# A change to a kernel

A Trainium2 kernel in Tile. Each change is traced through the code before it is run; then its result is given, and at the end why.

## The inputs

From the reference program:

~~~python
D_MODEL = 2048
BATCH = 1
SEQ = 512
DEPTH = 1
D_MIX = D_MODEL
CHUNK = 128
SGU_GROUPS = 8
SGU_DIM = (D_MIX // 2) // SGU_GROUPS
SGU_WIDTH = SGU_GROUPS * SGU_DIM
HEAD_DIM = 64
N_Q_HEADS = (D_MIX // 2) // HEAD_DIM
N_KV_HEADS = 2
WINDOW = 128
ATTN_WIDTH = N_Q_HEADS * HEAD_DIM
KV_WIDTH = N_KV_HEADS * HEAD_DIM
IN_WIDTH = 2 * SGU_WIDTH + ATTN_WIDTH + 2 * KV_WIDTH
PEER_HEADS = 8
N_KEYS = 128
N_EXPERTS = N_KEYS * N_KEYS
PEER_TOPK = 16
D_QUERY = 256
EXPERT_BLOCK = 128
EPS = 1e-6
kernel_name = "hybrid_gmlp_swa_sink_peer_block"
_first_inputs = setup_inputs
_narrow_inputs = setup_inputs
_drawn_inputs = setup_inputs
def setup_inputs(seed: int = 0) -> dict:
    key = jax.random.key(seed)
    ks = jax.random.split(key, 16)
    L = DEPTH
    def nrm(k, shape, scale):
        return jax.random.normal(k, shape, jnp.float32) * scale
    return {
        "x": nrm(ks[0], (BATCH, SEQ, D_MODEL), 1.0),
        "norm1_g": 1.0 + nrm(ks[1], (L, D_MODEL), 0.01),
        "w_in": nrm(ks[2], (L, D_MODEL, IN_WIDTH), D_MODEL ** -0.5),
        "sgu_ln_g": 1.0 + nrm(ks[3], (L, SGU_GROUPS, SGU_DIM), 0.01),
        "sgu_ln_b": nrm(ks[4], (L, SGU_GROUPS, SGU_DIM), 0.01),
        "w_spatial": nrm(ks[5], (L, SGU_GROUPS, CHUNK, CHUNK), CHUNK ** -0.5),
        "b_spatial": 1.0 + nrm(ks[6], (L, SGU_GROUPS, CHUNK), 0.01),
        "attn_sinks": nrm(ks[7], (L, N_Q_HEADS), 0.5),
        "w_out": nrm(ks[8], (L, D_MIX, D_MODEL), D_MIX ** -0.5),
        "norm2_g": 1.0 + nrm(ks[9], (L, D_MODEL), 0.01),
        "w_query": nrm(ks[10], (L, D_MODEL, PEER_HEADS * D_QUERY), D_MODEL ** -0.5),
        "sub_keys": nrm(ks[11], (L, 2, N_KEYS, D_QUERY // 2), (D_QUERY // 2) ** -0.5),
        "expert_down": nrm(ks[12], (L, N_EXPERTS, D_MODEL), D_MODEL ** -0.5),
        "expert_up": nrm(ks[13], (L, N_EXPERTS, D_MODEL), PEER_HEADS ** -0.5),
        "norm_f_g": 1.0 + nrm(ks[14], (D_MODEL,), 0.01),
    }
def setup_inputs(seed=0):
    import zlib
    import numpy as np
    out = dict(_first_inputs(seed))
    spreads = {}
    factors = {}
    for name, (base, spread) in spreads.items():
        noise = np.random.default_rng([zlib.crc32(name.encode()), seed]).standard_normal(out[name].shape)
        drawn = base * np.exp(spread * noise) if base else spread * noise
        out[name] = __import__('jax').numpy.asarray(drawn.astype(out[name].dtype))
    for name, factor in factors.items():
        out[name] = (out[name] * factor).astype(out[name].dtype)
    return out
def setup_inputs(seed=0):
    out = dict(_narrow_inputs(seed))
    wider = {'norm1_g': 4.32,
     'sgu_ln_g': 7.29,
     'sgu_ln_b': 7.58,
     'b_spatial': 5.83,
     'attn_sinks': 11.51,
     'norm2_g': 3.79,
     'norm_f_g': 6.27}
    for name, times in wider.items():
        mean = out[name].mean()
        out[name] = (mean + times * (out[name] - mean)).astype(out[name].dtype)
    return out
def setup_inputs(seed=0):
    import zlib
    import numpy as np
    out = dict(_drawn_inputs(seed))
    spreads = {}
    factors = {}
    for name, (base, spread) in spreads.items():
        noise = np.random.default_rng([zlib.crc32(name.encode()), seed]).standard_normal(out[name].shape)
        drawn = base * np.exp(spread * noise) if base else spread * noise
        out[name] = __import__('jax').numpy.asarray(drawn.astype(out[name].dtype))
    for name, factor in factors.items():
        out[name] = (out[name] * factor).astype(out[name].dtype)
    return out
~~~

## The kernel

This version passes the check below. Parts that the changes do not touch are left out, as marked.

~~~python
from collections import deque
from contextlib import ExitStack
import concourse.bass as bass
import concourse.tile as tile
from concourse import mybir
from concourse.masks import make_identity
from concourse._compat import with_exitstack
F32 = mybir.dt.float32
F32R = mybir.dt.float32r
BF16 = mybir.dt.bfloat16
I32 = mybir.dt.int32
U32 = mybir.dt.uint32
AF = mybir.ActivationFunctionType
OP = mybir.AluOpType
AX = mybir.AxisListType
PSUM = bass.MemoryType.PSUM
DRAM = bass.MemoryType.DRAM
P = 128
D = 2048
T = 512
NB = T // P
KT = D // P
# ... lines 23 to 25 left out
PH = 8
TOPK = 16
NK = 128
EPS = 1e-6
ND = 3
TD = ND * P
GB = ND
# ... lines 33 to 38 stand in the diff
class Filler:
    def __init__(self):
# ... lines 41 to 46 stand in the diff
    def tick(self, budget, pace=0.0):
        later, self.later = self.later, []
        for f in later:
# ... lines 50 to 61 stand in the diff
                self.credit -= 1.0
                self.paced.popleft()()
    def drain(self):
        while self.q or self.later:
            self.tick(1e9)
        while self.paced:
            self.paced.popleft()()
class Stream:
    LOAD, SPLIT = 2, 2
# ... lines 71 to 76 stand in the diff
            i = self.loaded
            self.raw[i] = self.pool.tile([P, 2048], F32, name="wraw", bufs=2)
            self.nc.sync.dma_start(self.raw[i], self.chunks[i])
            self.loaded += 1
    def make(self, n):
        while self.split < min(n, 2 * len(self.chunks)):
            p = self.split
            self.load(p // 2 + 1)
            src = self.raw[p // 2][:, (p % 2) * 1024:(p % 2 + 1) * 1024]
# ... lines 86 to 92 stand in the diff
                del self.raw[p // 2]
                self.load(p // 2 + 1 + self.LOAD)
    def get(self, p):
        self.make(p + 1 + self.SPLIT)
        return self.parts.pop(p)
@with_exitstack
def block_kernel(ctx, tc, a, out):
    nc = tc.nc
    ctx.enter_context(tc.manual_schedule())
    def mm3(ps, w, x, start, stop):
        (wh, wl), (xh, xl) = w, x
        nc.tensor.matmul(ps, wh, xh, start=start, stop=False)
        nc.tensor.matmul(ps, wh, xl, start=False, stop=False)
        nc.tensor.matmul(ps, wl, xh, start=False, stop=stop)
    def bcast(ap, n):
        return bass.AP(tensor=ap.tensor, offset=ap.offset, ap=[[0, P], [1, n]])
    const = ctx.enter_context(tc.tile_pool(name="const", bufs=1))
    wpool = ctx.enter_context(tc.tile_pool(name="wpool", bufs=2))
    dram = ctx.enter_context(tc.tile_pool(name="dram", bufs=1, space=DRAM))
    a_dram = dram.tile([NPRE, P, TD], F32, name="a_dram")
    g_dram = dram.tile([NTG, P, NK * TG], F32, name="g_dram")
    order = []
    done = 0
    for c in range(NCHUNK):
        need = min(NK, max(NPRE, CB * (c + 1) + 1))
        while done < need:
            order.append(("d", done))
            done += 1
        order.append(("u", c))
    chunks = [a["win"][i] for i in range(26)]
    chunks += [a["wout"][i] for i in range(16)]
    chunks += [a["wq"][i] for i in range(16)]
    for kind, i in order:
        if kind == "d":
            chunks.append(a["down"][i])
# ... lines 128 to 133 stand in the diff
    x_rows = a["x"].rearrange("(b p) d -> b p d", p=P)
    xs = []
    for b in range(NB):
        xt = pin.tile([P, D], F32, name=f"xt{b}")
        nc.sync.dma_start(xt, x_rows[b])
        xs.append(xt)
        if b == 0:
            gbc = pin.tile([P, D], F32, name="gbc")
            nc.scalar.dma_start(gbc, bcast(a["norm1_g"], D))
    W.load(2)
    ident = const.tile([P, P], F32, name="ident")
    make_identity(nc, ident)
# ... lines 146 to 150 left out
    half = const.tile([P, 32], F32, name="half")
    nc.gpsimd.memset(half, -0.5)
    subk = const.tile([P, 2, NK], F32, name="subk")
    nc.scalar.dma_start(subk, a["subk"].rearrange("i p k -> p i k"))
    def rstd_of(pool, sums, n, scale):
        v = pool.tile([P, n], F32, name="var")
        nc.vector.tensor_scalar(v, sums, scale, EPS, op0=OP.mult, op1=OP.add)
        r = pool.tile([P, n], F32, name="rstd", bufs=4)
        nc.gpsimd.tensor_tensor(r, v, half[:, :n], op=OP.pow)
        return r
    def to_columns(src, pairs, pool, tag, col):
        hi, lo = pairs
        for q in range(4):
            ps = pool.tile([P, 4, P], F32, name=tag)
            for j in range(4):
                k = 4 * q + j
                nc.tensor.transpose(ps[:, j, :], src[:, k * P:(k + 1) * P], ident)
            h = hi[:, 4 * q:4 * q + 4, col:col + P]
            nc.scalar.copy(h, ps)
            nc.vector.tensor_sub(lo[:, 4 * q:4 * q + 4, col:col + P], ps, h.bitcast(F32))
    ps1 = tc.alloc_tile_pool(name="ps1", bufs=1, space=PSUM, reuse_waits="tile")
    acc_tile = lambda: ps1.tile([P, 512], F32, name="acc", bufs=5)
    tr_tile = lambda: ps1.tile([P, 512], F32, name="tr", bufs=3)
    pmix = tc.alloc_tile_pool(name="pmix", bufs=1, side="right")
    uT = pmix.tile([P, GROUPS, T], F32, name="uT")
    qT = pmix.tile([P, GROUPS, T], F32, name="qT")
    phT = tc.alloc_tile_pool(name="phT", bufs=1, side="right")
    hT = [phT.tile([P, KT, T], F32R, name=f"hT{i}") for i in range(2)]
    class Tr:
        def tile(self, shape, dt, name):
# ... lines 181 to 191 stand in the diff
    vT = pa.tile([P, T], F32, name="vT")
    va = pa.tile([P, NB, P], F32, name="va")
    vg = pa.tile([P, NB, GROUPS * P], F32, name="vg")
    lng = pa.tile([P, GROUPS * P], F32, name="lng")
# ... lines 196 to 200 left out
    nc.scalar.dma_start(sink, bcast(a["sinks"], HEADS))
    nc.scalar.dma_start(lng, bcast(a["ln_g"], GROUPS * P))
    nc.scalar.dma_start(lnb, bcast(a["ln_b"], GROUPS * P))
    nc.scalar.dma_start(bsb.rearrange("p g t -> p (g t)"), bcast(a["b_s"], GROUPS * P))
    for g in range(GROUPS):
        nc.gpsimd.affine_select(out=wsT[:, g, :], in_=wsT[:, g, :], pattern=[[1, P]],
                                compare_op=OP.is_ge, fill=0.0, base=0, channel_multiplier=-1)
    mask = pa.tile([P, 2 * P], F32, name="mask")
    nc.gpsimd.memset(mask, 0.0)
    nc.gpsimd.affine_select(out=mask, in_=mask, pattern=[[1, 2 * P]], compare_op=OP.is_ge,
                            fill=-BIG, base=-1, channel_multiplier=-1)
    nc.gpsimd.affine_select(out=mask, in_=mask, pattern=[[-1, 2 * P]], compare_op=OP.is_ge,
                            fill=-BIG, base=P, channel_multiplier=1)
    def column_tile(evac):
        nonlocal piece
        ps = acc_tile()
        for h in range(2):
            hi, lo = W.get(piece)
            piece += 1
            for k in range(8):
                kt = 8 * h + k
                mm3(ps, (hi[:, k * P:(k + 1) * P], lo[:, k * P:(k + 1) * P]),
                    (hT[0][:, kt, :], hT[1][:, kt, :]), kt == 0, kt == KT - 1)
            if h == 1:
                evac(ps)
            fill.tick(2.5)
    column_tile(lambda ps: nc.scalar.copy(kT, ps))
    column_tile(lambda ps: nc.scalar.copy(vT, ps))
    def v_rows():
        t = tr_tile()
        for b in range(NB):
            nc.tensor.transpose(t[:, b * P:(b + 1) * P], vT[:, b * P:(b + 1) * P], ident)
        nc.scalar.copy(va.rearrange("p b d -> p (b d)"), t)
    fill.add(0.0, v_rows)
    for i in range(8):
        column_tile(lambda ps, i=i: nc.scalar.copy(qT[:, i, :], ps))
    def attention(b):
# ... lines 238 to 240 left out
        def heads(hf):
            rows = slice(hf * HD, (hf + 1) * HD)
# ... lines 243 to 246 left out
            def scores():
                for hp in range(4):
# ... lines 249 to 254 left out
                    nc.vector.scalar_tensor_tensor(
                        s[:, 2 * hp:2 * hp + 2, :w],
                        ps[:, :2 * w].rearrange("p (j k) -> p j k", j=2), HD ** -0.5,
                        mask[:, None, 2 * P - w:].to_broadcast([P, 2, w]),
                        op0=OP.mult, op1=OP.add)
                nc.vector.tensor_reduce(mx, s[:, :, :w], axis=AX.X, op=OP.max)
# ... lines 261 to 263 left out
                for l in range(8):
                    nc.scalar.activation(s[:, l, :w], s[:, l, :w], AF.Exp, bias=neg[:, l:l + 1],
                                         accum_out=den[:, l:l + 1])
# ... lines 267 to 270 left out
            def turn(hps):
                for hp in hps:
                    ps = tr_tile()
                    for j in range(2):
                        for kb in range(nk):
                            nc.tensor.transpose(ps[:, (j * nk + kb) * P:(j * nk + kb + 1) * P],
                                                s[:, 2 * hp + j, kb * P:(kb + 1) * P], ident)
# ... lines 278 to 307 left out
    steps = []
    for b in range(NB):
        heads, columns = attention(b)
        steps.append((heads, 0))
        steps.append((heads, 1))
        steps.append((columns, None))
    def flat():
        for f, hf in steps:
            if hf is None:
# ... lines 317 to 319 left out
    for f in flat():
        fill.add(2.0, f if f is not None else (lambda: None))
    for cg in range(2):
        ps = [acc_tile() for _ in range(NB)]
        for i in range(8):
            hi, lo = W.get(piece)
            piece += 1
            for b in range(NB):
                for k in range(2):
                    kt = 2 * i + k
                    mm3(ps[b], (hT[0][:, kt, b * P:(b + 1) * P], hT[1][:, kt, b * P:(b + 1) * P]),
                        (hi[:, k * 512:(k + 1) * 512], lo[:, k * 512:(k + 1) * 512]),
# ... lines 332 to 334 left out
            fill.tick(1.0)
    def layernorm(b):
# ... lines 337 to 341 left out
        r = rstd_of(pa, mv[:, :, 1], GROUPS, 1.0)
        def rest():
            for g in range(GROUPS):
                v = vg[:, b, g * P:(g + 1) * P]
                nc.vector.tensor_scalar(v, v, mv[:, g, 0:1], r[:, g:g + 1], op0=OP.subtract,
                                        op1=OP.mult)
# ... lines 348 to 351 left out
    for g in range(GROUPS):
        if g < 2:
            for b in (2 * g, 2 * g + 1):
                rests.append(layernorm(b))
        elif g == 2:
            for f in rests:
                f()
        column_tile(lambda ps, g=g: nc.scalar.activation(uT[:, g, :], ps, AF.Gelu))
        def gate(g):
            ps = tr_tile()
            for b in range(NB):
# ... lines 363 to 365 left out
            nc.vector.tensor_tensor(tmp.rearrange("p (b t) -> p b t", b=NB),
                                    ps.rearrange("p (b t) -> p b t", b=NB),
                                    bsb[:, g:g + 1, :].to_broadcast([P, NB, P]), op=OP.add)
# ... lines 369 to 373 left out
    fill.drain()
    pa.release()
    phT.release()
    pn = tc.alloc_tile_pool(name="pn", bufs=1, reuse_waits="tile")
    pmx = tc.alloc_tile_pool(name="pmx", bufs=1, reuse_waits="tile")
    mix = []
    for r in range(KT):
        src = uT[:, r, :] if r < 8 else qT[:, r - 8, :]
        hi = pmx.tile([P, T], F32R, name=f"mxh{r}")
        lo = pmx.tile([P, T], F32R, name=f"mxl{r}")
        nc.scalar.copy(hi, src)
        nc.vector.tensor_sub(lo, src, hi.bitcast(F32))
        mix.append((hi, lo))
    pmix.release()
    pacc = ctx.enter_context(tc.tile_pool(name="pacc", bufs=1, side="right", reuse_waits="tile"))
    acc = [pacc.tile([P, D], F32, name=f"x{b}") for b in range(NB)]
    h2g = pacc.tile([P, D], F32, name="h2g")
    for b in range(NB):
        nc.scalar.dma_start(acc[b], x_rows[b])
    gb2 = pn.tile([P, D], F32, name="gb2")
# ... lines 394 to 399 stand in the diff
            hi, lo = W.get(piece)
            piece += 1
            for b in range(NB):
                for k in range(2):
                    r = 2 * i + k
                    mm3(ps[b], (mix[r][0][:, b * P:(b + 1) * P], mix[r][1][:, b * P:(b + 1) * P]),
                        (hi[:, k * 512:(k + 1) * 512], lo[:, k * 512:(k + 1) * 512]),
                        r == 0, r == KT - 1)
                if i == 7:
# ... lines 409 to 436 stand in the diff
    def best16(src, v, k):
        nc.vector.max(v[:, :8], src)
        nc.vector.max_index(k[:, :8], v[:, :8], src)
        nc.vector.match_replace(out=src, in_to_replace=v[:, :8], in_values=src, imm_value=-BIG)
        nc.vector.max(v[:, 8:], src)
        nc.vector.max_index(k[:, 8:], v[:, 8:], src)
# ... lines 443 to 454 stand in the diff
        def f():
            ps = tr_tile()
            for c in range(4):
                nc.tensor.transpose(ps[:, c * P:(c + 1) * P], qg_rows[:, c * P:(c + 1) * P], ident)
            qg = pq.tile([P, 4, P], F32, name="qg")
            nc.scalar.copy(qg.rearrange("p c t -> p (c t)"), ps)
            for b in (GB, *range(ND)):
                ps = tr_tile()
                for c in range(4):
# ... lines 464 to 470 stand in the diff
        return f
    pq = tc.alloc_tile_pool(name="pq", bufs=1, reuse_waits="tile")
    pending = None
    for g in range(4):
        cols = [acc_tile() for _ in range(4)]
        rows = acc_tile()
        for i in range(8):
            hi, lo = W.get(piece)
            piece += 1
            for k in range(2):
                kt = 2 * i + k
                for c in range(4):
                    w = slice(k * 512 + c * P, k * 512 + (c + 1) * P)
                    mm3(cols[c][:, :TD], (hi[:, w], lo[:, w]), (h2d[0][:, kt, :], h2d[1][:, kt, :]),
                        kt == 0, kt == KT - 1)
                w = slice(k * 512, (k + 1) * 512)
                mm3(rows, (h2gT[0][:, kt, :], h2gT[1][:, kt, :]), (hi[:, w], lo[:, w]),
# ... lines 488 to 494 stand in the diff
        qr = pq.tile([P, 512], F32, name="qr")
# ... lines 496 to 514 stand in the diff
                oh4 = oh.rearrange("p (h k) r -> p h k r", h=PH)
                nc.vector.tensor_tensor(oh4, oh4,
                                        keyf[:, :, i, None, :].to_broadcast([P, PH, TOPK, TOPK]),
                                        op=OP.mult)
# ... lines 519 to 524 stand in the diff
            nc.scalar.activation(z, z, AF.Exp)
            sm = small[:, 3, 0:PH]
# ... lines 527 to 561 stand in the diff
                    c = 4 * n + j
                    if n % 2:
                        nc.scalar.activation(p1[:, j, :], iota, AF.Abs, bias=t[:, 0, c:c + 1])
                    nc.vector.tensor_scalar(p2[:, j, :], iota, t[:, 1, c:c + 1],
                                            t[:, 2, c:c + 1], op0=OP.is_equal, op1=OP.mult)
                if n % 2:
                    nc.scalar.activation(p1, p1, AF.Relu, bias=1.0, scale=-1.0)
                else:
                    nc.vector.tensor_tensor(
                        p1, niota[:, None, :].to_broadcast([P, 4, P]),
                        t[:, 0, 4 * n:4 * n + 4, None].to_broadcast([P, 4, P]), op=OP.is_equal)
                def products():
                    ps = tr2()
                    for j in range(4):
# ... lines 576 to 601 stand in the diff
        pending()
    last_scores()
    ph2g.release()
# ... lines 605 to 620 stand in the diff
    ga = {}
    g4 = {}
    a_sb = {}
    def g_load(n):
        if n < NK // 4 and n not in g4:
            t = late["pg"].tile([P, NTG, 4 * TG], F32, name="g4", bufs=2)
            nc.sync.dma_start(t, g_dram[:, :, n * 4 * TG:(n + 1) * 4 * TG].rearrange("g p c -> p g c"))
# ... lines 628 to 634 stand in the diff
        g_load(b // 4)
        t = a_sb.pop(b)
        t3 = t.rearrange("p (g t) -> p g t", g=NTG)
        g = g4[b // 4][:, :, (b % 4) * TG:(b % 4 + 1) * TG]
        nc.vector.tensor_tensor(t3, t3, g, op=OP.mult)
        hi = late["pg"].tile([P, TD], F32R, name="gah", bufs=10)
        lo = late["pg"].tile([P, TD], F32R, name="gal", bufs=10)
        nc.scalar.copy(hi, t)
        nc.vector.tensor_sub(lo, t, hi.bitcast(F32))
        ga[b] = (hi, lo)
        if b % 4 == 3:
            del g4[b // 4]
# ... lines 647 to 654 stand in the diff
            src, j, h = units[u]
            t = late["pg"].tile([P, D // 2], F32, name="row", bufs=4)
            nc.gpsimd.indirect_dma_start(
                out=t, out_offset=None, in_=src,
                in_offset=bass.IndirectOffsetOnAxis(ap=idx[:, j, h:h + 1], axis=0))
            rows_of[u] = t
    def unit(u):
        def f():
            t = rows_of.pop(u)
# ... lines 664 to 680 stand in the diff
    tick_no = 0
    def tick():
        nonlocal tick_no
        tick_no += 1
        if "pg" in late:
            fill.tick(0.0, pace)
        else:
            fill.tick(2.3)
    pace = 0.0
    def down(b):
        nonlocal piece
        ps = ps2.tile([P, TD], F32, name="dn", bufs=2)
        for h in range(2):
            hi, lo = W.get(piece)
            piece += 1
            for k in range(8):
                kt = 8 * h + k
                w = slice(k * P, (k + 1) * P)
                mm3(ps, (hi[:, w], lo[:, w]), (h2d[0][:, kt, :], h2d[1][:, kt, :]),
                    kt == 0, kt == KT - 1)
# ... lines 701 to 719 stand in the diff
                for k in range(2):
                    j = 2 * i + k
                    e = ga[CB * c + j]
                    for b in range(ND):
                        t = slice(b * P, (b + 1) * P)
                        mm3(ps[b], (e[0][:, t], e[1][:, t]),
# ... lines 726 to 776 stand in the diff
    w = inp["w_in"][0].reshape(KT, P, 3328)
    def column(cols):
        return w[:, :, cols].transpose(1, 0, 2).reshape(P, 2048)
    win = [column(slice(3072, 3200)), column(slice(3200, 3328))]
    for i in range(8):
        q = np.concatenate([w[:, :, 2048 + i * HD:2048 + (i + 1) * HD],
                            w[:, :, 2048 + (8 + i) * HD:2048 + (9 + i) * HD]], axis=2)
        win.append(q.transpose(1, 0, 2).reshape(P, 2048))
    for g in range(2):
        for j in range(4):
            win.append(w[4 * j:4 * j + 4, :, 1024 + g * 512:1024 + (g + 1) * 512]
                       .transpose(1, 0, 2).reshape(P, 2048))
    win += [column(slice(g * P, (g + 1) * P)) for g in range(8)]
# ... lines 790 to 792 left out
    heads = wo[1024:].reshape(2, 8, HD, D).transpose(1, 0, 2, 3).reshape(1024, D)
    dn = inp["expert_down"][0]
    up = inp["expert_up"][0]
    return {
        "x": c(inp["x"].reshape(T, D)),
        "norm1_g": c(inp["norm1_g"].reshape(D)),
        "norm2_g": c(inp["norm2_g"].reshape(D)),
        "norm_f_g": c(inp["norm_f_g"].reshape(D)),
# ... lines 801 to 809 left out
        "down": c(dn.reshape(NK, NK, KT, P).transpose(1, 3, 2, 0).reshape(NK, P, 2048)),
        "up": c(up.reshape(NK, NCHUNK, 2, 4, 4, 512).transpose(1, 4, 2, 0, 3, 5)
                .reshape(NCHUNK * 8, P, 2048)),
        "down_rows": c(dn.reshape(2 * NK * NK, D // 2)),
        "up_rows": c(up.reshape(2 * NK * NK, D // 2)),
    }
def kernel(**inputs):
# ... lines 817 to 821 left out
    for name, v in lay_out({k: np.asarray(v) for k, v in inputs.items()}).items():
        arrays[f"in_{name}"] = v
        aps[name] = nc.dram_tensor(f"in_{name}", v.shape, mybir.dt.from_np(v.dtype),
                                   kind="ExternalInput").ap()
    out = nc.dram_tensor("out", (T, D), F32, kind="ExternalOutput").ap()
# ... lines 827 to 829 left out
    return r.results[0]["out"].reshape(1, T, D)
~~~

## The check

Each version is built for the chip and then run in the instruction-level simulator with its race detector on. The run must end, and the outputs must be finite and agree with the reference within bounds. A version can fail by a data race, a semaphore race, a deadlock, NaN or inf, wrong values, a read of memory that it has not written, or a refusal by the build. The simulator fills memory that was never written with NaN and refuses most reads of bytes that still belong to an earlier tile. Tile gives a tile its slot at its first write; tiles of one tag take their slots in the order in which the code first writes them, while other ready work may be reordered; a deadlock over slots is found when the kernel is built.

## Change 1, to the kernel above

~~~diff
--- before.py
+++ after.py
@@ -33,6 +33,7 @@
 CB = 8
 NCHUNK = NK // CB
 NPRE = 40
+OPEN = NPRE - 2
 TG = 32
 NTG = TD // TG
 BIG = 3.0e38
@@ -41,6 +42,7 @@
         self.q = deque()
         self.paced = deque()
         self.later = []
+        self.left = 0.0
         self.credit = 0.0
     def add(self, cost, fn):
         self.q.append((cost, fn))
@@ -50,12 +52,13 @@
             r = f()
             if r is not None:
                 self.later.append(r)
-        while self.q and budget > 0:
+        self.left = min(self.left, 0.0) + budget
+        while self.q and self.left > 0:
             cost, fn = self.q.popleft()
             r = fn()
             if r is not None:
                 self.later.append(r)
-            budget -= cost
+            self.left -= cost
         if not self.q:
             self.credit += pace
             while self.paced and self.credit >= 1.0:
@@ -71,6 +74,7 @@
     def __init__(self, nc, pool, chunks):
         self.nc, self.pool, self.chunks = nc, pool, chunks
         self.raw, self.parts = {}, {}
+        self.on_pool = []
         self.loaded = self.split = 0
     def load(self, n):
         while self.loaded < min(n, len(self.chunks)):
@@ -86,7 +90,8 @@
             hi = self.pool.tile([P, 1024], F32R, name="whi", bufs=4)
             lo = self.pool.tile([P, 1024], F32R, name="wlo", bufs=4)
             self.nc.scalar.copy(hi, src)
-            self.nc.vector.tensor_sub(lo, src, hi.bitcast(F32))
+            eng = self.nc.gpsimd if any(p in r for r in self.on_pool) else self.nc.vector
+            eng.tensor_sub(lo, src, hi.bitcast(F32))
             self.parts[p] = (hi, lo)
             self.split += 1
             if p % 2:
@@ -128,6 +133,7 @@
         else:
             chunks += [a["up"][8 * i + j] for j in range(8)]
     W = Stream(nc, wpool, chunks)
+    W.on_pool = [range(0, 4), range(2 * 42 - 2, 2 * 58)]
     fill = Filler()
     piece = 0
     pin = tc.alloc_tile_pool(name="pin", bufs=1)
@@ -181,11 +187,13 @@
             return ps1.tile(shape, dt, name="tr", bufs=3)
     ss = pin.tile([P, NB], F32, name="ss")
     junk = pin.tile([P, D], BF16, name="junk")
-    for b in range(NB):
-        nc.scalar.activation(junk, xs[b], AF.Square, accum_out=ss[:, b:b + 1])
-        r = rstd_of(pin, ss[:, b:b + 1], 1, 1.0 / D)
-        nc.vector.scalar_tensor_tensor(xs[b], xs[b], r, gbc, op0=OP.mult, op1=OP.mult)
-        to_columns(xs[b], hT, Tr(), "tr", b * P)
+    for b in range(NB + 1):
+        if b < NB:
+            nc.scalar.activation(junk, xs[b], AF.Square, accum_out=ss[:, b:b + 1])
+            r = rstd_of(pin, ss[:, b:b + 1], 1, 1.0 / D)
+            nc.vector.scalar_tensor_tensor(xs[b], xs[b], r, gbc, op0=OP.mult, op1=OP.mult)
+        if b:
+            to_columns(xs[b - 1], hT, Tr(), "tr", (b - 1) * P)
     pin.release()
     pa = tc.alloc_tile_pool(name="pa", bufs=1, reuse_waits="tile")
     kT = pa.tile([P, T], F32, name="kT")
@@ -394,6 +402,8 @@
     nc.scalar.dma_start(gb2, bcast(a["norm2_g"], D))
     ss4 = pn.tile([P, NB, 4], F32, name="ss4")
     junk = pn.tile([P, 512], BF16, name="junk2")
+    sst = pn.tile([P, NB], F32, name="sst")
+    r2 = []
     for q in range(4):
         ps = [acc_tile() for _ in range(NB)]
         for i in range(8):
@@ -409,28 +419,32 @@
                     y = acc[b][:, q * 512:(q + 1) * 512]
                     nc.vector.tensor_add(y, ps[b], y)
                     nc.scalar.activation(junk, y, AF.Square, accum_out=ss4[:, b, q:q + 1])
+                    if q == 3:
+                        nc.vector.tensor_reduce(sst[:, b:b + 1], ss4[:, b, :], axis=AX.X, op=OP.add)
+                        r2.append(rstd_of(pn, sst[:, b:b + 1], 1, 1.0 / D))
     pmx.release()
     ph2 = tc.alloc_tile_pool(name="ph2", bufs=1, side="right", reuse_waits="tile")
     h2d = [ph2.tile([P, KT, TD], F32R, name=f"h2d{i}") for i in range(2)]
+    psc = tc.alloc_tile_pool(name="psc", bufs=1, side="right", reuse_waits="tile")
     ph2g = tc.alloc_tile_pool(name="ph2g", bufs=1, side="right", reuse_waits="tile")
     h2gT = [ph2g.tile([P, KT, P], F32R, name=f"h2gT{i}") for i in range(2)]
-    sst = pn.tile([P, NB], F32, name="sst")
-    nc.vector.tensor_reduce(sst, ss4, axis=AX.X, op=OP.add)
-    r2 = rstd_of(pn, sst, NB, 1.0 / D)
+    turned = []
     for b in range(NB):
         if b == GB:
             dst, col, parts = h2g, 0, h2gT
         else:
             dst, col, parts = pn.tile([P, D], F32, name="xn", bufs=2), b * P, h2d
-        nc.vector.scalar_tensor_tensor(dst, acc[b], r2[:, b:b + 1], gb2, op0=OP.mult, op1=OP.mult)
-        to_columns(dst, parts, Tr(), "tr", col)
+        nc.vector.scalar_tensor_tensor(dst, acc[b], r2[b], gb2, op0=OP.mult, op1=OP.mult)
+        turned.append((dst, parts, Tr(), "tr", col))
+        if b:
+            to_columns(*turned.pop(0))
+    to_columns(*turned.pop(0))
     pn.release()
     ptk = ctx.enter_context(tc.tile_pool(name="ptk", bufs=1, reuse_waits="tile"))
     idx = ptk.tile([P, P, 2], I32, name="idx")
     gate_g = ptk.tile([P, P], F32, name="gate_g")
     wgt = ptk.tile([P, P], F32, name="wgt")
     psel = tc.alloc_tile_pool(name="psel", bufs=1, reuse_waits="tile")
-    val = [psel.tile([P, PH, 2, TOPK], F32, name=f"val{b}") for b in range(NB)]
     key = [psel.tile([P, PH, 2, TOPK], U32, name=f"key{b}") for b in range(NB)]
     top = [psel.tile([P, PH, TOPK], F32, name=f"top{b}") for b in range(NB)]
     pos = [psel.tile([P, PH, TOPK], U32, name=f"pos{b}") for b in range(NB)]
@@ -443,12 +457,13 @@
     def choose(b, g, h, s):
         def f():
             hh = 2 * g + h
+            val = psc.tile([P, 2, TOPK], F32, name="val", bufs=2)
             for i in range(2):
-                best16(s[:, (2 * h + i) * NK:(2 * h + i + 1) * NK], val[b][:, hh, i, :],
+                best16(s[:, (2 * h + i) * NK:(2 * h + i + 1) * NK], val[:, i, :],
                        key[b][:, hh, i, :])
-            cand = psel.tile([P, TOPK, TOPK], F32, name="cand")
-            nc.vector.tensor_tensor(cand, val[b][:, hh, 0, :, None].to_broadcast([P, TOPK, TOPK]),
-                                    val[b][:, hh, 1:2, :].to_broadcast([P, TOPK, TOPK]), op=OP.add)
+            cand = psc.tile([P, TOPK, TOPK], F32, name="cand")
+            nc.vector.tensor_tensor(cand, val[:, 0, :, None].to_broadcast([P, TOPK, TOPK]),
+                                    val[:, 1:2, :].to_broadcast([P, TOPK, TOPK]), op=OP.add)
             best16(cand.rearrange("p a b -> p (a b)"), top[b][:, hh, :], pos[b][:, hh, :])
         return f
     def score_group(g, qd, qg_rows):
@@ -464,7 +479,7 @@
                     q = qg[:, c, :] if b == GB else qd[:, c, b * P:(b + 1) * P]
                     nc.tensor.matmul(ps[:, c * NK:(c + 1) * NK], q, subk[:, c % 2, :],
                                      start=True, stop=True)
-                s = psel.tile([P, 4 * NK], F32, name="sc", bufs=4)
+                s = psc.tile([P, 4 * NK], F32, name="sc", bufs=4)
                 nc.scalar.copy(s, ps)
                 for h in range(2):
                     fill.add(4.0, choose(b, g, h, s))
@@ -488,7 +503,7 @@
                     kt == 0, kt == KT - 1)
             if i == 0 and pending is not None:
                 pending()
-            fill.tick(3.5)
+            fill.tick(5.0)
         qd = pq.tile([P, 4, TD], F32, name="qd")
         for c in range(4):
             nc.scalar.copy(qd[:, c, :], cols[c][:, :TD])
@@ -496,19 +511,21 @@
         nc.scalar.copy(qr, rows)
         pending = score_group(g, qd, qr)
     def decode(b):
-        small = psel.tile([P, 4, P], F32, name="dec")
-        ints = psel.tile([P, 2, P], U32, name="deci")
-        keyf = psel.tile([P, PH, 2, TOPK], F32, name="keyf")
-        flat = pos[b].rearrange("p h k -> p (h k)")
-        ef = pear.tile([P, 3, P], F32, name="ef")
+        t = {}
         def first():
+            t["small"] = small = pear.tile([P, 4, P], F32, name="dec")
+            t["keyf"] = keyf = pear.tile([P, PH, 2, TOPK], F32, name="keyf")
+            t["ef"] = pear.tile([P, 3, P], F32, name="ef")
+            ints = pear.tile([P, 2, P], U32, name="deci")
+            flat = pos[b].rearrange("p h k -> p (h k)")
             nc.vector.tensor_scalar(ints[:, 0, :], flat, 4, None, op0=OP.logical_shift_right)
             nc.vector.tensor_scalar(ints[:, 1, :], flat, TOPK - 1, None, op0=OP.bitwise_and)
             nc.vector.tensor_copy(small[:, 0:2, :], ints)
             nc.vector.tensor_copy(keyf, key[b])
         def pick(i):
             def f():
-                oh = psel.tile([P, P, TOPK], BF16, name="oh")
+                small, keyf, ef = t["small"], t["keyf"], t["ef"]
+                oh = pear.tile([P, P, TOPK], BF16, name="oh")
                 nc.vector.tensor_tensor(oh, small[:, i, :, None].to_broadcast([P, P, TOPK]),
                                         iota[:, None, :TOPK].to_broadcast([P, P, TOPK]),
                                         op=OP.is_equal)
@@ -519,6 +536,7 @@
                 nc.vector.tensor_reduce(ef[:, i, :], oh, axis=AX.X, op=OP.add)
             return f
         def gates():
+            small = t["small"]
             z = small[:, 2, :].rearrange("p (h k) -> p h k", h=PH)
             nc.vector.tensor_tensor(z, top[b], top[b][:, :, 0:1].to_broadcast([P, PH, TOPK]),
                                     op=OP.subtract)
@@ -527,35 +545,34 @@
             nc.vector.tensor_reduce(sm, z, axis=AX.X, op=OP.add)
             inv = small[:, 3, PH:2 * PH]
             nc.vector.reciprocal(inv, sm)
-            dst = gate_g if b == GB else ef[:, 2, :]
+            dst = gate_g if b == GB else t["ef"][:, 2, :]
             nc.vector.tensor_tensor(dst.rearrange("p (h k) -> p h k", h=PH), z,
                                     inv[:, :, None].to_broadcast([P, PH, TOPK]), op=OP.mult)
-        fill.add(0.6, first)
-        fill.add(6.5, pick(0))
-        fill.add(6.5, pick(1))
-        fill.add(0.8, gates)
-        return ef
-    def gather_index(ef):
+        return t, [(0.8, first), (6.6, pick(0)), (6.6, pick(1)), (0.9, gates)]
+    def gather_index(t):
         def f():
+            ef = t["ef"]
             e = ef[:, 2, :]
             nc.vector.tensor_scalar(e, ef[:, 0, :], 2.0 * NK, None, op0=OP.mult)
             nc.vector.scalar_tensor_tensor(idx[:, :, 0], ef[:, 1, :], 2.0, e, op0=OP.mult,
                                            op1=OP.add)
             nc.vector.tensor_scalar(idx[:, :, 1], idx[:, :, 0], 1.0, None, op0=OP.add)
         return f
-    def table(b, ef):
+    def table(b, choice):
         eT = {}
         def turn():
             ps = tr2()
             for i in range(3):
-                nc.tensor.transpose(ps[:, i * P:(i + 1) * P], ef[:, i, :], ident)
-            t = pear.tile([P, 3, P], F32, name="eT")
+                nc.tensor.transpose(ps[:, i * P:(i + 1) * P], choice["ef"][:, i, :], ident)
+            t = pear.tile([P, 3, P], F32, name="eT", bufs=2)
             nc.scalar.mul(t[:, 0, :], ps[:, :P], -1.0)
             nc.scalar.copy(t[:, 1:3, :].rearrange("p a t -> p (a t)"), ps[:, P:3 * P])
             eT[0] = t
         def quad(n):
             def f():
                 t = eT[0]
+                if len(ready) == 2:
+                    ready.popleft()()
                 p1 = pear.tile([P, 4, P], F32, name="p1", bufs=2)
                 p2 = pear.tile([P, 4, P], F32, name="p2", bufs=2)
                 for j in range(4):
@@ -576,26 +593,35 @@
                         nc.tensor.matmul(ps[:, j * P:(j + 1) * P], p1[:, j, :], p2[:, j, :],
                                          start=True, stop=True)
                     if n % 8 == 0:
+                        if "pool" not in stage:
+                            psc.release()
+                            stage["pool"] = tc.alloc_tile_pool(name="pst", bufs=1, side="right",
+                                                               reuse_waits="tile")
                         for h in range(2):
-                            stage[h] = pear.tile([P, NK // 2, TG], F32, name="stage", bufs=3)
+                            stage[h] = stage["pool"].tile([P, NK // 2, TG], F32, name="stage",
+                                                          bufs=4)
                     o = 4 * (n % 8)
                     for h in range(2):
                         nc.scalar.copy(stage[h][:, :, o:o + 4],
                                        ps.rearrange("p (t h k) -> p h k t", t=4, h=2)[:, h])
                     if n % 8 == 7:
                         for h in range(2):
-                            half = slice(h * NK * TG // 2, (h + 1) * NK * TG // 2)
-                            nc.scalar.dma_start(g_dram[4 * b + n // 8][:, half],
+                            part = slice(h * NK * TG // 2, (h + 1) * NK * TG // 2)
+                            nc.scalar.dma_start(g_dram[4 * b + n // 8][:, part],
                                                 stage[h].rearrange("p k t -> p (k t)"))
-                return products
+                ready.append(products)
+                return take
             return f
-        fill.add(0.5, turn)
-        for n in range(32):
-            fill.add(1.35, quad(n))
+        return turn, [quad(n) for n in range(32)]
     stage = {}
+    ready = deque()
+    def take():
+        if ready:
+            ready.popleft()()
     ps1.release()
     ps2 = ctx.enter_context(tc.tile_pool(name="ps2", bufs=1, space=PSUM, reuse_waits="tile"))
-    tr2 = lambda: ps2.tile([P, 512], F32, name="tr", bufs=2)
+    pst2 = tc.alloc_tile_pool(name="pst2", bufs=1, space=PSUM, reuse_waits="tile")
+    tr2 = lambda: pst2.tile([P, 512], F32, name="tr", bufs=2)
     def last_scores():
         nonlocal tr_tile
         tr_tile = tr2
@@ -605,16 +631,36 @@
     pq.release()
     pear = tc.alloc_tile_pool(name="pear", bufs=1, reuse_waits="tile")
     def start_tables():
-        ef = decode(GB)
-        fill.add(0.4, gather_index(ef))
+        choice, steps = decode(GB)
+        for step in steps:
+            fill.add(*step)
+        fill.add(0.4, gather_index(choice))
+        choice, steps = decode(0)
+        for step in steps:
+            fill.add(*step)
+        turn, quads = table(0, choice)
+        fill.add(6.0, lambda: turn)
         for b in range(ND):
-            ef = decode(b)
-            table(b, ef)
+            ahead = []
+            if b + 1 < ND:
+                choice, steps = decode(b + 1)
+                next_turn, next_quads = table(b + 1, choice)
+                ahead = [*steps, (2.0, lambda t=next_turn: t)]
+            for n, f in enumerate(quads):
+                fill.add(1.4, f)
+                if n >= 4 and n % 4 == 0 and ahead:
+                    fill.add(*ahead.pop(0))
+            if b + 1 < ND:
+                quads = next_quads
     start_tables()
     late = {}
     def open_late():
         pear.release()
         psel.release()
+        stage["pool"].release()
+        pst2.release()
+        pgp = ctx.enter_context(tc.tile_pool(name="pgp", bufs=1, space=PSUM, reuse_waits="tile"))
+        late["half"] = pgp.tile([P, D // 2], F32, name="half_row")
         pg = ctx.enter_context(tc.tile_pool(name="pg", bufs=1, reuse_waits="tile"))
         late["pg"] = pg
         late["dots"] = pg.tile([P, P, 2], F32, name="dots")
@@ -628,7 +674,7 @@
             g4[n] = t
     def a_load(b):
         if b < NPRE and b not in a_sb:
-            t = late["pg"].tile([P, TD], F32, name="aa", bufs=3)
+            t = late["pg"].tile([P, TD], F32, name="aa", bufs=4)
             nc.sync.dma_start(t, a_dram[b])
             a_sb[b] = t
     def make_ga(b):
@@ -647,8 +693,7 @@
             g_load(b // 4 + 1)
     n_down = a["down_rows"]
     n_up = a["up_rows"]
-    units = [(n_down, j, h) for j in range(P) for h in range(2)]
-    units += [(n_up, j, h) for j in range(P) for h in range(2)]
+    units = [(src, j, h) for src in (n_down, n_up) for h in range(2) for j in range(P)]
     rows_of = {}
     def fetch(u):
         if u < len(units):
@@ -664,17 +709,21 @@
             src, j, h = units[u]
             dots = late["dots"]
             cols = slice(h * D // 2, (h + 1) * D // 2)
+            half = late["half"]
+            if j == 0:
+                nc.scalar.copy(half, (h2g if src is n_down else acc[GB])[:, cols])
             if src is n_down:
-                jk = late["pg"].tile([P, D // 2], BF16, name="jk")
-                nc.vector.scalar_tensor_tensor(jk, t, 1.0, h2g[:, cols], op0=OP.mult, op1=OP.mult,
+                nc.vector.scalar_tensor_tensor(t, t, 1.0, half, op0=OP.mult, op1=OP.mult,
                                                accum_out=dots[:, j, h:h + 1])
                 if u == 2 * P - 1:
                     nc.vector.tensor_tensor(wgt, dots[:, :, 0], dots[:, :, 1], op=OP.add)
                     nc.scalar.activation(wgt, wgt, AF.Gelu)
                     nc.vector.tensor_mul(wgt, wgt, gate_g)
             else:
-                y = acc[GB][:, cols]
-                nc.vector.scalar_tensor_tensor(y, t, wgt[:, j:j + 1], y, op0=OP.mult, op1=OP.add)
+                nc.vector.scalar_tensor_tensor(half, t, wgt[:, j:j + 1], half, op0=OP.mult,
+                                               op1=OP.add)
+                if j == P - 1:
+                    nc.scalar.copy(acc[GB][:, cols], half)
             fetch(u + 4)
         return f
     n_ticks = sum(2 if k == "d" else 16 for k, _ in order)
@@ -701,19 +750,31 @@
             if h == 0:
                 tick()
         if b < NPRE:
-            t = pear.tile([P, TD], F32, name="asp", bufs=2)
+            if b < OPEN:
+                t = pear.tile([P, TD], F32, name="asp", bufs=2)
+            else:
+                t = late["pg"].tile([P, TD], F32, name="aa", bufs=4)
             nc.scalar.activation(t, ps, AF.Gelu)
             nc.scalar.dma_start(a_dram[b], t)
         else:
-            t = late["pg"].tile([P, TD], F32, name="aa", bufs=3)
+            t = late["pg"].tile([P, TD], F32, name="aa", bufs=4)
             nc.scalar.activation(t, ps, AF.Gelu)
             a_sb[b] = t
             make_ga(b)
         tick()
     def up(c):
         nonlocal piece
+        nxt = CB * (c + 1) if CB * (c + 1) < NPRE else None
         for q in range(4):
+            if nxt is not None and q in (1, 2):
+                for j in range(2):
+                    if q == 1:
+                        a_load(nxt + j)
+                    else:
+                        make_ga(nxt + j)
+                        a_load(nxt + 2 + j)
             ps = [ps2.tile([P, 512], F32, name="up", bufs=4) for _ in range(ND)]
+            cols = slice(q * 512, (q + 1) * 512)
             for i in range(4):
                 hi, lo = W.get(piece)
                 piece += 1
@@ -726,51 +787,77 @@
                             (hi[:, k * 512:(k + 1) * 512], lo[:, k * 512:(k + 1) * 512]),
                             j == 0, j == CB - 1)
                         if j == CB - 1:
-                            y = acc[b][:, q * 512:(q + 1) * 512]
+                            y = acc[b][:, cols]
                             nc.vector.tensor_add(y, ps[b], y)
-                    nxt = CB * (c + 1) + j
+                            if c == NCHUNK - 1:
+                                nc.scalar.activation(late["junk"], y, AF.Square,
+                                                     accum_out=late["ss"][:, b, q:q + 1])
+                                e2 = nc.vector if q == 3 else nc.gpsimd
+                                e2.tensor_mul(y, y, late["gf"][:, cols])
+                                if q == 3:
+                                    last_norm(b)
                     if q == 3:
                         del ga[CB * c + j]
-                        if CB * (c + 1) < NPRE:
-                            a_load(nxt)
-                            if j >= 1:
-                                make_ga(nxt - 1)
-                            if j == CB - 1:
-                                make_ga(nxt)
+                        if nxt is not None and j < CB - 2:
+                            make_ga(nxt + 2 + j)
+                            if j < CB - 4:
+                                a_load(nxt + 4 + j)
                 tick()
+    o_rows = out.rearrange("(b p) d -> b p d", p=P)
+    def open_last():
+        ph2.release()
+        pfin = ctx.enter_context(tc.tile_pool(name="pfin", bufs=1, side="right",
+                                              reuse_waits="tile"))
+        late["fin"] = pfin
+        late["gf"] = pfin.tile([P, D], F32, name="gf")
+        nc.scalar.dma_start(late["gf"], bcast(a["norm_f_g"], D))
+        late["junk"] = pfin.tile([P, 512], BF16, name="junk3")
+        late["ss"] = pfin.tile([P, NB, 4], F32, name="ss3")
+    def last_norm(b):
+        pfin = late["fin"]
+        sf = pfin.tile([P, 1], F32, name="sf", bufs=4)
+        nc.vector.tensor_reduce(sf, late["ss"][:, b, :], axis=AX.X, op=OP.add)
+        r = rstd_of(pfin, sf, 1, 1.0 / D)
+        if b % 2:
+            nc.scalar.mul(acc[b], acc[b], r)
+        else:
+            nc.vector.tensor_scalar_mul(acc[b], acc[b], r)
+        nc.sync.dma_start(o_rows[b], acc[b])
+    def gathered_norm():
+        y = acc[GB]
+        for q in range(4):
+            cols = slice(q * 512, (q + 1) * 512)
+            nc.scalar.activation(late["junk"], y[:, cols], AF.Square,
+                                 accum_out=late["ss"][:, GB, q:q + 1])
+            nc.vector.tensor_mul(y[:, cols], y[:, cols], late["gf"][:, cols])
+        last_norm(GB)
+    def start_gather():
+        nonlocal pace
+        pace = len(units) / (n_ticks - tick_no - 24.0)
+        for u in range(4):
+            fetch(u)
+        for u in range(len(units)):
+            fill.paced.append(unit(u))
     for kind, i in order:
-        if kind == "d":
-            down(i)
-            if i == NPRE - 1:
-                fill.drain()
-                open_late()
-                left = n_ticks - tick_no
-                pace = len(units) / (left - 24.0)
-                for u in range(4):
-                    fetch(u)
-                for u in range(len(units)):
-                    fill.paced.append(unit(u))
-                a_load(0)
-                a_load(1)
-                for b in range(CB):
-                    a_load(b + 2)
-                    make_ga(b)
-        else:
+        if kind == "u":
             up(i)
+            continue
+        down(i)
+        if i == OPEN - 1:
+            fill.drain()
+            open_late()
+            start_gather()
+            for b in range(3):
+                a_load(b)
+        elif OPEN <= i < NPRE:
+            for b in range(4 * (i - OPEN), 4 * (i - OPEN) + 4):
+                make_ga(b)
+                if b + 3 < CB:
+                    a_load(b + 3)
+        elif i == NK - 1:
+            open_last()
+            fill.paced.append(gathered_norm)
     fill.drain()
-    fin = late["pg"]
-    ph2.release()
-    pfin = ctx.enter_context(tc.tile_pool(name="pfin", bufs=1, side="right", reuse_waits="tile"))
-    gf = pfin.tile([P, D], F32, name="gf")
-    nc.scalar.dma_start(gf, bcast(a["norm_f_g"], D))
-    junk = pfin.tile([P, D], BF16, name="junk3")
-    o_rows = out.rearrange("(b p) d -> b p d", p=P)
-    sf = pfin.tile([P, NB], F32, name="sf")
-    for b in (GB, *range(ND)):
-        nc.scalar.activation(junk, acc[b], AF.Square, accum_out=sf[:, b:b + 1])
-        r = rstd_of(pfin, sf[:, b:b + 1], 1, 1.0 / D)
-        nc.vector.scalar_tensor_tensor(acc[b], acc[b], r, gf, op0=OP.mult, op1=OP.mult)
-        nc.sync.dma_start(o_rows[b], acc[b])
 def lay_out(inp):
     import numpy as np
     c = np.ascontiguousarray
~~~

### Trace

1. Hunks in order.
- `OPEN = 38`.
- `Filler.tick` carries overspent budget in `self.left`.
- `Stream.on_pool`: the `wlo` subtraction goes to GpSimd for pieces 0-3 and 82-115.
- The norm1 loop is skewed by one block.
- `sst` and per-block `r2` (tag `rstd`, bufs=4) are formed inside the w_out loop.
- New right-side pool `psc`; `xn` transposes are skewed through `turned`.
- `val`, `cand`, `sc` move to `psc`; the tick budget becomes 5.0.
- `decode` tiles move to `pear`; `eT` gets bufs=2; the `ready` deque is new; `stage` moves to pool `pst` (bufs=4); `tr` moves to PSUM pool `pst2`.
- Decode of block b+1 is interleaved with the quads of block b.
- `open_late` adds PSUM `half_row` [128,1024]; `aa` gets bufs=4; `units` are reordered with h outer.
- `down`, `up` and the main loop: new `a_load`/`make_ga` schedule; the final norm is folded in; `open_last`.

2. Is the GpSimd subtraction legal? `src`, `hi` and `lo` are all in `wpool` (SBUF), so no PSUM operand arises. `lo` is F32R. Whether GpSimd may write float32r, the Trainium skill does not say; the point stays open as a build risk.

3. Skewed loops. `xs[b]` are four separate tiles, each scaled one trip before its transpose. `xn` bufs=2: b=0 and b=1 take the two slots, then `turned.pop(0)` reads b=0. b=2 reuses that slot after those reads are traced. b=3 writes `h2g`. Four `r2` tiles fit `bufs=4`. `ss4[:, b, :]` is complete, because the q=3 Square precedes the reduce on the page.

4. Can `psc.release()` come before a `choose`? `last_scores()` queues the final `choose` items before `start_tables()` queues any quad, and `fill.q` is first in, first out. The first `products` therefore follows every use of `val`, `cand` and `sc`. `ph2g.release()` has already run, so `psc` is the top right-side pool.

5. `ready`. A quad that finds two pending `products` runs the oldest before it takes `p1`/`p2`. At most one older pair is then unread, which bufs=2 holds. Each quad returns one `take`, and `drain` loops on `self.later`, so nothing is left over. Order is kept, so `stage[h]` is renewed at n%8==0 and stored at n%8==7.

6. `ef`, `dec` and `keyf` with one slot each. `gather_index(GB)` is queued before `first` of block 0. `lambda: turn` defers `turn` to the next tick, and its cost 6.0 exceeds the budget 2.3, so `eT[0]` exists before quad 0. For block b+1, `first`, `pick(0)`, `pick(1)`, `gates` and the turn enter after n=4, 8, 12, 16, 20. `turn(b)` has long since read the old `ef`. `next_turn` runs at a tick start about eleven quads ahead of use. A third `eT` reuses the first slot after block 0's quads.

7. PSUM banks. `ps2`: `dn` 2 × 1536 B padded to 2 banks, `up` 4 banks. `pst2` takes 2 banks and is released before `half_row` (4096 B, 2 banks). The total is 8 either way. `half` is one PSUM tensor input per VectorE op and is written as fp32, both legal. With h outer, `half` is refilled at `j == 0` and written back at `j == P - 1`. `dots` is complete at u=255, where `wgt` forms. `up` adds only to `acc[0..2]`, so `acc[GB]` has no second writer.

8. `aa` slots (4) around `OPEN`, numbered by first write.
- After `down(37)`: t0-t2 = a0, a1, a2.
- `down(38)`: t3, read by its store to `a_dram[38]`.
- Then `make_ga(0)`, `a_load(3)`=t4, `make_ga(1)`, t5=a4, `make_ga(2)`, t6=a5, `make_ga(3)`, t7=a6. Each needs a slot that the preceding `make_ga` or the store frees.
- `down(39)`: t8 with a4, a5, a6 live, which makes four. `make_ga(4)`, `a_load(7)`, then `make_ga(5..7)`.
- `a_load(b)` tests `b not in a_sb`. Lines 628-634 show `make_ga` opening; a popped b is not reloaded by the printed loop, since arguments only rise.

Does any load of `a_dram[b]` precede its store? a38 and a39 are loaded in `up(3)`, after both stores.

9. `order`. `need = min(128, max(40, 8(c+1)+1))`: c=0..3 give 40, c=4 gives 41, c=5 gives 49, c=14 gives 121, c=15 gives 128. So d0-39, u0-u3, d40, u4, d41-48, u5, ..., d121-127, u15.

10. `gah`/`gal` slots (10) in `up(c)` with `nxt`=8, 16, 24, 32. Eight are live at entry. q=1 loads nxt and nxt+1. q=2 makes both (10 live) and loads nxt+2, nxt+3. At q=3, j=0 has issued its matmuls, so `make_ga(nxt+2)` takes the slot of the oldest tile. j=0..5 make nxt+2..nxt+7 and j=0..3 load nxt+4..nxt+7, each two steps before its use. At c=4, `nxt` is None and ga32-40 make nine. Before u5, ga40-48 make nine.

11. `g4` bufs=2. The condition on `g_load(b // 4 + 1)` at line 647 onward is only partly printed. `make_ga` is still called in rising b, so the sequence of `g4` uses is unchanged. All `g_dram` stores are traced by the `fill.drain()` at i=37, ahead of the first `g_load`.

12. `open_last` at `down(127)`: `ph2.release()` follows the last read of `h2d`. `pst` was released in `open_late`, so stack order holds. `gf`, `junk3` and `ss3` exist before `up(15)`. `rstd_of` reads the const `half`; the names in `unit` are local.

13. Final norm. Squares are taken on `y` before `y * gf`, then the whole row is scaled by `r`. That equals x·r·g. Every `ss[:, b, q]` is written before `last_norm(b)` at q=3. `gathered_norm` is last in `paced`, after the write-back at u=511. GpSimd's `tensor_mul` touches `acc` and `gf`, both SBUF.

14. Pacing. `n_ticks` = 128×2 + 16×16 = 512, `tick_no` = 76, `pace` = 512/412, so the units end after about 412 of 436 ticks. `gathered_norm` is appended at tick 496 and runs at the next tick on accumulated credit. `down(37)` still writes `asp` in `pear` (37 < 38), and later blocks use `pg`.

15. SBUF. `psc` holds 8192 + 1024 + 256 B per partition, the first two moved from `psel`, but now beside `pn`. `stage` is 4 × 8 KiB against 3 × 8 KiB, partly in the space `psc` frees. `oh`, `dec`, `deci` and `keyf` move about 8 KiB to `pear`. `aa` adds 1.5 KiB and `jk` removes 2 KiB. The total cannot be formed from the printed pools.

16. Weighing. No traced slot count, index or read order fails. The riskiest new access is the reuse of `p1`/`p2` under deferred `products`, closed by `if len(ready) == 2: ready.popleft()()`. What remains possible is a build refusal, either over the float32r output on GpSimd or over SBUF space in the table phase. The forecast is a pass.

Verdict before the run: it passes the check (chance of passing: 62 in 100).

### Result

The version passed the check.

## Why change 1 passed

A near version deadlocked:

~~~text
DeadlockException: Deadlock detected!
Tile tr_9613 (needed by I-9614, InstMatmult from kernel.py::591) is waiting for a slot of tag 'tr' (without tag= or offset=, a tile's tag is its name) of pool 'pst2' (bufs=2); all of that tag's slots are held by tr_9599, tr_9606.
Tile p1_9246 (needed by I-9248, InstActivation from kernel.py::579) is waiting for a slot of tag 'p1' (without tag= or offset=, a tile's tag is its name) of pool 'pear' (bufs=2); all of that tag's slots are held by p1_9228, p1_9239.
[cut]
~~~

From that version to this one:

~~~diff
--- before.py
+++ after.py
@@ -572,4 +572,6 @@
             def f():
                 t = eT[0]
+                if len(ready) == 2:
+                    ready.popleft()()
                 p1 = pear.tile([P, 4, P], F32, name="p1", bufs=2)
                 p2 = pear.tile([P, 4, P], F32, name="p2", bufs=2)
@@ -605,11 +607,16 @@
                     if n % 8 == 7:
                         for h in range(2):
-                            half = slice(h * NK * TG // 2, (h + 1) * NK * TG // 2)
-                            nc.scalar.dma_start(g_dram[4 * b + n // 8][:, half],
+                            part = slice(h * NK * TG // 2, (h + 1) * NK * TG // 2)
+                            nc.scalar.dma_start(g_dram[4 * b + n // 8][:, part],
                                                 stage[h].rearrange("p k t -> p (k t)"))
-                return products
+                ready.append(products)
+                return take
             return f
         return turn, [quad(n) for n in range(32)]
     stage = {}
+    ready = deque()
+    def take():
+        if ready:
+            ready.popleft()()
     ps1.release()
     ps2 = ctx.enter_context(tc.tile_pool(name="ps2", bufs=1, space=PSUM, reuse_waits="tile"))
~~~

The tightest place is `quad`, where `p1` and `p2` have `bufs=2` and their readers, the matmuls in `products`, are traced later. The rule comes from the code and Tile's slot allocation: a tag with two slots takes a third first write only once an earlier tile's readers can finish.

In the near version `return products` put the readers into `self.later` until the next tick. With budget 2.3 and cost 1.4, at most two quads fit in a tick. But `drain` calls `self.tick(1e9)`, which runs every queued quad before any of their `products`. Every further `p1` is then traced ahead of the readers of the earlier ones, and the ScalarE activations of those quads stand ahead of the copies out of `tr`.

The message fits: `p1_9246`, needed by an activation, waits behind `p1_9228` and `p1_9239`. `tr_9613` waits behind `tr_9599` and `tr_9606`. The message is cut, so the closing edge is read from the code: `p1` is freed by the matmuls, which need a `tr` slot, and `tr` is freed by `nc.scalar.copy(stage[h]...)`, on the same ScalarE queue as the blocked activation.

`if len(ready) == 2: ready.popleft()()` traces the oldest readers before the new `p1` is taken, so at most one older pair is unread. The near version gave no program. The passing version was not run on a chip here.

The trace in hindsight. The forecast was right. Step 5 decided it, and step 16 named the guard line.

Step 6 is right in "`next_turn` runs at a tick start about eleven quads ahead of use", but it did not show it. That holds only if a budgeted tick takes the turn from the queue. `self.tick(1e9)` in `drain` empties the queue before `self.later` runs, so a turn still queued there would come after its quads. The pass shows this did not occur. The margin is narrow: the cost queued ahead of the last turn is 174.2, and the 76 ticks before the drain give 76 × 2.3 = 174.8.

Step 15's "but now beside `pn`" concerns the pools, which are open together; the `psc` tiles are first written after `pn.release()`.

Step 11 is false in "only partly printed": `make_ga` is printed whole, and `g_load(b // 4 + 1)` stands under `if b % 4 == 3:`, right after `del g4[b // 4]`. The step's conclusion holds.

The pass settles both build doubts: the float32r write on GpSimd and SBUF space. It settles nothing about the chip.

To carry over. When the readers of a tile are deferred through a work queue, count how many producers can be traced before the first reader on every path, the unlimited-budget drain included, and compare that count with the tag's `bufs`.
